# A change to a kernel

A Trainium2 kernel in raw Bass for eight cores. Each change is traced through the code before it is run; then its result is given, and at the end why.

## The inputs

From the reference program:

~~~python
D_MODEL = 1024
BATCH = 2
SEQ = 8192
DEPTH = 1
PLE_DIM = 256
N_HEADS = 4
NOPE_DIM = 128
ROPE_DIM = 64
V_DIM = 128
QK_DIM = NOPE_DIM + ROPE_DIM
Q_LORA = 256
KV_LORA = 128
ATTN_WIDTH = N_HEADS * V_DIM
CONV_WIDTH = D_MODEL - ATTN_WIDTH
CONV_K = 3
ROPE_THETA = 10000.0
RMS_EPS = 1e-6
Q_BLOCK = 128
NEG_INF = -1e30
IN_WIDTHS = (Q_LORA, KV_LORA, ROPE_DIM, ATTN_WIDTH,
             CONV_WIDTH, CONV_WIDTH, CONV_WIDTH, CONV_WIDTH)
IN_TOTAL = Q_LORA + KV_LORA + ROPE_DIM + ATTN_WIDTH + 4 * CONV_WIDTH
def setup_inputs(seed: int = 0) -> dict:
    key = jax.random.key(seed)
    ks = jax.random.split(key, 20)
    f32 = jnp.float32
    def nrm(k, shape, fan_in):
        return jax.random.normal(k, shape, f32) * (fan_in ** -0.5)
    def gain(k, n):
        return 1.0 + 0.02 * jax.random.normal(k, (DEPTH, n), f32)
    x = jax.random.normal(ks[0], (BATCH, SEQ, D_MODEL), f32)
    p = jax.random.normal(ks[1], (DEPTH, BATCH, SEQ, PLE_DIM), f32)
    positions = jnp.broadcast_to(jnp.arange(SEQ, dtype=jnp.int32)[None, :], (BATCH, SEQ))
    return {
        "x": x,
        "p": p,
        "positions": positions,
        "g_in": gain(ks[2], D_MODEL),
        "w_in": nrm(ks[3], (DEPTH, D_MODEL, IN_TOTAL), D_MODEL),
        "g_cq": gain(ks[4], Q_LORA),
        "w_uq": nrm(ks[5], (DEPTH, Q_LORA, N_HEADS * QK_DIM), Q_LORA),
        "g_ckv": gain(ks[6], KV_LORA),
        "w_ukv": nrm(ks[7], (DEPTH, KV_LORA, N_HEADS * (NOPE_DIM + V_DIM)), KV_LORA),
        "g_q": gain(ks[8], QK_DIM),
        "g_k": gain(ks[9], QK_DIM),
        "conv_w": nrm(ks[10], (DEPTH, CONV_K, CONV_WIDTH), CONV_K),
        "g_oa": gain(ks[11], ATTN_WIDTH),
        "g_oc": gain(ks[12], CONV_WIDTH),
        "w_o": nrm(ks[13], (DEPTH, D_MODEL, D_MODEL), D_MODEL),
        "w_pl": nrm(ks[14], (DEPTH, PLE_DIM, D_MODEL), PLE_DIM),
        "w_plg": nrm(ks[15], (DEPTH, D_MODEL, D_MODEL), D_MODEL),
        "g_pl": gain(ks[16], D_MODEL),
    }
~~~

## The kernel

This version passes the check below. Parts that the changes do not touch are left out, as marked.

~~~python
import math
import numpy as np
import concourse.bass as bass
import concourse.mybir as mybir
from concourse.bass_utils import run_bass_kernel_spmd
F32 = mybir.dt.float32
BF16 = mybir.dt.bfloat16
I32 = mybir.dt.int32
AF = mybir.ActivationFunctionType
ALU = mybir.AluOpType
AX = mybir.AxisListType
NEG = -30000.0
WARM = 8
EPS = 1e-6
NXT = 3
NPT = 6
NG = 16
NT = 64
NM = 4
TWO_PI = 2.0 * math.pi
SIN_SCALE = TWO_PI * (1.0 - 2e-6)
class Tally:
    def __init__(self, nc, table):
        self.nc, self.table = nc, table
        self.sems, self.total, self.marks = {}, {}, {}
    def _sem(self, name):
        if name not in self.sems:
            self.sems[name] = self.nc.alloc_semaphore(name)
            self.total[name] = 0
        return self.sems[name]
    def sig(self, name, *key, by=1):
        sem = self._sem(name)
        self.total[name] += by
        assert (name, key) not in self.marks, (name, key)
        self.marks[(name, key)] = self.total[name]
        return sem, by
    def dma(self, name, *key):
        return self.sig(name, *key, by=16)
    def on(self, name, *key):
        sem = self._sem(name)
        if self.table is None:
            return sem, 1
        return sem, self.table[(name, key)]
def weave(items, skew, live):
    todo, now, since, out = list(items), [], skew, []
    while todo or now:
        if todo and len(now) < live and since >= skew:
            now.append([todo.pop(0), 0])
            since = 0
        for a in list(now):
            name, n = a[0][:-1], a[0][-1]
            out.append((name, a[1]))
            a[1] += 1
            if a[1] == n:
                now.remove(a)
        since += 1
    return out
def bc(ap, axis, n):
    a = ap.unsqueeze(axis)
    shp = list(a.shape)
    shp[axis] = n
    return a.broadcast_to(shp)
def flat(ap):
    return ap.rearrange("p a b -> p (a b)")
def kv_round(r):
    items = []
    if r < NG:
        items.append(("front", r, 8))
    if 0 <= r - 1 < NG:
        items.append(("a", r - 1, 12))
    if 0 <= r - 2 < NG:
        items.append(("b", r - 2, 14))
    return weave(items, 0, 3)
def jobs_in_round(r):
    return [(k, st) for k, st in kv_round(r) if (k[0] == "a" and st == 11) or (k[0] == "b" and st == 13)]
class Plan:
    pass
def build_once(table):
    nc = bass.Bass("TRN2", target_bir_lowering=False)
    T = Tally(nc, table)
    sig, on, dma = T.sig, T.on, T.dma
    D = {}
    def din(name, shape, dt=F32):
        D[name] = nc.dram_tensor(name, list(shape), dt, kind="ExternalInput").ap()
    din("x_kv", [8192, 1024])
    din("x_own", [16, 128, 1024])
    din("x_halo", [32, 1024])
# ... lines 88 to 107 left out
    out = nc.dram_tensor("out_own", [16, 128, 1024], F32, kind="ExternalOutput").ap()
# ... lines 109 to 111 left out
    def A(name, shape, dt):
        nb = size[dt]
        for d in shape[1:]:
            nb *= d
        off = pos[0]
        pos[0] += (nb + 63) // 64 * 64
        assert pos[0] <= nc.sbuf_top, (name, pos[0])
        return nc.alloc_sbuf_tensor_at(name, list(shape), dt, offset=off)
    bk = [nc.alloc_psum_tensor("bk%d" % i, [128, 512], F32) for i in range(8)]
    def bkb(i):
        return bk[i][:].bitcast(BF16)
    w_own = A("w_own", [128, 8, 2816], BF16)
    w_kv = A("w_kv", [128, 8, 192], BF16)
    w_uq = A("w_uq", [128, 2, 768], BF16)
    w_uk = A("w_uk", [128, 4, 128], BF16)
# ... lines 127 to 132 left out
    idf = A("idf", [128, 128], F32)
    idb = A("idb", [128, 128], BF16)
    maskb = A("maskb", [128, 8, 128], BF16)
    invf = A("invf", [128, 32], F32)
    g_in_pp = A("s_g_in_pp", [128, 8], F32)
# ... lines 138 to 141 left out
    gq_pp = A("gq_pp", [128, 1], F32)
    gk_pp = A("gk_pp", [128, 1], F32)
    gqk_pp = A("gqk_pp", [128, 1], F32)
    g_ckv_b = A("g_ckv_b", [128, 128], F32)
    g_kr_b = A("g_kr_b", [128, 64], F32)
    g_qr_b = A("g_qr_b", [128, 64], F32)
    epsb = A("epsb", [128, 1], F32)
    b192 = A("b192", [128, 1], F32)
    zerob = A("zerob", [128, 1], F32)
    ones_bf = A("ones_bf", [128, 128], BF16)
    ones_f = A("ones_f", [128, 1], F32)
    cosQ = A("cosQ", [128, 16, 32], F32)
    sinQ = A("sinQ", [128, 16, 32], F32)
    xThalo = A("xThalo", [128, 8, 16, 2], BF16)
    QpT = A("QpT", [128, 4, 512], BF16)
    QrT = A("QrT", [128, 2, 4, 512], BF16)
    sza = A("sza", [128, 4, 512], BF16)
    ycT = A("ycT", [128, 4, 512], BF16)
    poso_i = A("poso_i", [128, 16], I32)
    region = pos[0]
    xt = [A("xt%d" % i, [128, 1024], F32) for i in range(NXT)]
    cosK = A("cosK", [128, 64, 32], F32)
    sinK = A("sinK", [128, 64, 32], F32)
    wsts = [A("wst", [128, 1504], F32), A("wst_b", [128, 1504], F32)]
    over = pos[0]
    masks_f = A("masks_f", [128, 8, 128], F32)
    posk_i = A("posk_i", [128, 64], I32)
    xh_f = A("xh_f", [32, 1024], F32)
    posf = A("posf", [128, 64], F32)
    ang = A("ang", [128, 64, 32], F32)
    tu = [A("tu0", [128, 2048], F32), A("tu1", [128, 2048], F32)]
    tn = [A("tn0", [128, 2048], I32)] * 2
    hj = A("hj", [32, 1024], BF16)
    hs = A("hs", [32, 1], F32)
    hb = A("hb", [32, 1024], BF16)
    pos[0] = over
    xb = [A("xb0", [128, 1024], BF16), A("xb1", [128, 1024], BF16)]
    sqj = A("sqj", [128, 1024], BF16)
    xTg = [A("xTg0", [128, 8, 512], BF16), A("xTg1", [128, 8, 512], BF16)]
    ssqx = [A("ssqx0", [128, 4], F32), A("ssqx1", [128, 4], F32)]
    rstdx = [A("rstdx0", [128, 4], F32), A("rstdx1", [128, 4], F32)]
    csts = [A("cst0", [128, 4, 192], F32), A("cst1", [128, 4, 192], F32)]
    scr = A("scr", [128, 768], F32)
    sqk = A("sqk", [128, 4, 512], BF16)
    ssqc = A("ssqc", [128, 4], F32)
    ssqps = [A("ssqp0", [128, 4], F32), A("ssqp1", [128, 4], F32)]
    rstdc = A("rstdc", [128, 4], F32)
    vtmp = A("vtmp", [128, 4, 128], F32)
    ssqkn = A("ssqkn", [128, 4, 4], F32)
    krg = A("krg", [128, 4, 64], F32)
    ra = A("ra", [128, 4, 64], F32)
    rb = A("rb", [128, 4, 64], F32)
    krd = A("krd", [128, 4, 128], BF16)
    pos[0] = region
    w_o = A("s_w_o", [128, 8, 1024], BF16)
    w_plg = A("s_w_plg", [128, 8, 1024], BF16)
    w_pl = A("s_w_pl", [128, 2, 1024], BF16)
# ... lines 199 to 268 left out
        jobs.append((D["w_uq"][c * 128:(c + 1) * 128, :], 768, [(w_uq[:, c, :], 0, 768)], g_cq_pp[:, c:c + 1]))
    NJ = len(jobs)
    epi_jobs = [(D["w_o"], w_o, c, g_o_pp) for c in range(8)] + [(D["w_plg"], w_plg, c, g_pl_pp) for c in range(8)]
    epi_jobs += [(D["w_pl"], w_pl, c, None) for c in range(2)]
    NE = len(epi_jobs)
    def epi_job_engine(k):
        return "act" if epi_jobs[k][3] is not None and k % 2 else "dve"
    def key_blocks(m):
        return 16 * m + 16
    def c0_of(m, kb):
        r = kb - 16 * m
        return 0 if r < 0 else (r // 4) * 128
    def it_of(m, h, kb):
        return h * key_blocks(m) + kb
    L1_ORDER = weave([("l1", s, 6) for s in range(4)], 1, 2)
    CZ_ORDER = weave([("cq", 0, 10)] + [("za", s, 3) for s in range(4)], 2, 3)
    Q_ORDER = weave([("q", s, 10) for s in range(4)], 4, 2)
    CONV_ORDER = weave([("cv", j, 12) for j in range(4)], 5, 2)
    EPI_ORDER = weave([("ep", s, 18) for s in range(4)], 8, 2)
    def sync_program(sp):
        def ld_x(t):
            if t >= NXT:
                sp.wait_ge(*on("sqx", t - NXT))
                sp.wait_ge(*on("xb", t - NXT))
            sp.dma_start(out=xt[t % NXT][:], in_=D["x_kv"][t * 128:(t + 1) * 128, :]).then_inc(*dma("xin%d" % (t % NXT), t))
        def ld_job(k):
            if k >= NJ:
                return
            if k >= 2:
                sp.wait_ge(*on("wjob", k - 2))
            elif k == 0:
                sp.wait_ge(*on("Aabs"))
            src, n = jobs[k][0], jobs[k][1]
            sp.dma_start(out=wsts[k % 2][:, 0:n], in_=src).then_inc(*dma("wst%d" % (k % 2), k))
        for t in range(NXT):
            ld_x(t)
        for dst, src in ((idf, D["ident"]), (invf, D["inv_freq"].partition_broadcast(128)), (posk_i, D["pos_kv"]),
                         (poso_i, D["pos_own"]), (g_in_pp, D["g_in_pp"]), (g_pl_pp, D["g_pl_pp"]),
                         (g_o_pp, D["g_o_pp"]), (g_cq_pp, D["g_cq_pp"]), (cw, D["conv_wT"]),
                         (gq_pp, D["g_q"][0:128].rearrange("(p o) -> p o", o=1)),
                         (gk_pp, D["g_k"][0:128].rearrange("(p o) -> p o", o=1)),
                         (g_ckv_b, D["g_ckv"].partition_broadcast(128)),
                         (g_kr_b, D["g_k"][128:192].partition_broadcast(128)),
                         (g_qr_b, D["g_q"][128:192].partition_broadcast(128))):
            sp.dma_start(out=dst[:], in_=src).then_inc(*dma("const", dst.name))
        sp.dma_start(out=masks_f[:], in_=D["masks"]).then_inc(*dma("late", "masks"))
        sp.dma_start(out=xh_f[:], in_=D["x_halo"]).then_inc(*dma("late", "halo"))
        for hf in range(2):
            if hf:
                sp.wait_ge(*on("w_kv", hf - 1))
            sp.dma_start(out=wsts[0][:, 0:768].rearrange("p (c n) -> p c n", c=4),
                         in_=D["w_in"][hf * 512:(hf + 1) * 512, 256:448].rearrange("(c p) n -> p c n", p=128)
                         ).then_inc(*dma("wst0", "kv", hf))
        sp.wait_ge(*on("w_kv", 1))
        sp.dma_start(out=wsts[0][:, 0:1024], in_=D["w_ukv"]).then_inc(*dma("wst0", "ukv"))
        ld_job(0)
        ld_job(1)
        ld_x(NXT)
        nj = 0
        for r in range(NG + 2):
            for (kind, G), st in kv_round(r):
                if kind == "front" and st % 2 == 0 and 4 * G + st // 2 + 1 < NT:
                    t = 4 * G + st // 2 + 1
                    if t + NXT < NT:
                        ld_x(t + NXT)
                elif (kind == "a" and st == 11) or (kind == "b" and st == 13):
                    ld_job(nj + 2)
                    nj += 1
        for m in range(NM):
            for (_, s), st in L1_ORDER:
                if st == 0:
                    t = 4 * m + s
                    if m == 0 and s == 0:
                        sp.wait_ge(*on("KrT", NG - 1))
                        sp.wait_ge(*on("krd", NG - 1))
                    if m > 0 and s < 2:
                        sp.wait_ge(*on("fin", 4 * m - 1, 1))
                    if s >= 2:
                        sp.wait_ge(*on("sqo", t - 2))
                        sp.wait_ge(*on("xob", t - 2))
                    sp.dma_start(out=xos[s % 2][:], in_=D["x_own"][t]).then_inc(*dma("xo%d" % (s % 2), t))
            if m == 0:
                sp.wait_ge(*on("ycT", 0, 3))
                for k in range(NE):
                    if k >= 4:
                        sp.wait_ge(*on("epi_" + epi_job_engine(k - 4), k - 4))
                    src, _, c, _ = epi_jobs[k]
                    sp.dma_start(out=wst2[k % 4][:], in_=src[c * 128:(c + 1) * 128, :]).then_inc(
                        *dma("w2_%d" % (k % 4), k))
            for (_, s), st in EPI_ORDER:
                t = 4 * m + s
                if st == 0:
# ... lines 361 to 363 left out
                    if s >= 2:
                        sp.wait_ge(*on("x1", t - 2, 1))
                        sp.wait_ge(*on("pb16", t - 2))
                    sp.dma_start(out=xrs[s % 2][:], in_=D["x_own"][t]).then_inc(*dma("xr%d" % (s % 2), t))
                    sp.dma_start(out=pfs[s % 2][:], in_=D["p_own"][t]).then_inc(*dma("p%d" % (s % 2), t))
                elif st == 17:
                    sp.wait_ge(*on("fin", t, 1))
                    sp.dma_start(out=out[t], in_=outst[t % 2][:]).then_inc(*dma("out%d" % (t % 2), t))
        sp.wait_ge(*on("out0", 14))
        sp.wait_ge(*on("out1", 15))
    def tensor_program(pe):
        pe.wait_ge(*on("idb"))
        pe.wait_ge(*on("hb"))
        for c in range(8):
            ins = pe.transpose(out=bkb(0).rearrange("p (c t) -> p c t", c=8)[:, c, 0:32],
                               in_=hb[:, c * 128:(c + 1) * 128], identity=idb[0:32, 0:32])
        ins.then_inc(*sig("htr"))
        pe.wait_ge(*on("wst0", "ukv"))
        wukv = wsts[0][:, 0:1024].rearrange("p (h n) -> p h n", h=4)
        for h in range(4):
            ins = pe.transpose(out=bk[1][:, h * 128:(h + 1) * 128], in_=wukv[:, h, 0:128], identity=idf[:])
        ins.then_inc(*sig("uktr"))
        def front(G, st):
            if st % 2:
                t = 4 * G + st // 2
                pe.wait_ge(*on("xb", t))
                if t >= 2:
                    pe.wait_ge(*on("xTg", t - 2))
                elif t == 0:
                    pe.wait_ge(*on("xThalo"))
                else:
                    pe.wait_ge(*on("Aabs"))
                dst = bkb(t % 2).rearrange("p (c t) -> p c t", c=8)
                for c in range(8):
                    ins = pe.transpose(out=dst[:, c, :], in_=xb[t % 2][:, c * 128:(c + 1) * 128], identity=idb[:])
                ins.then_inc(*sig("xtr", t))
        def back_a(G, st):
            if st < 2:
                for tq in (2 * st, 2 * st + 1):
                    pe.wait_ge(*on("xTg", 4 * G + tq))
                    if G == 0:
                        pe.wait_ge(*on("w_kv", 1))
                    elif tq % 2 == 0:
                        pe.wait_ge(*on("cst", G - 1, tq + 1))
                    pcv = bk[2 + tq // 2][:, (tq % 2) * 192:(tq % 2) * 192 + 192]
                    for c in range(8):
                        ins = pe.matmul(pcv, lhsT=xTg[G % 2][:, c, tq * 128:(tq + 1) * 128], rhs=w_kv[:, c, :],
                                        start=c == 0, stop=c == 7)
                    ins.then_inc(*sig("cvmm", G, tq))
            elif st == 10:
                pe.wait_ge(*on("Vp", G))
                if G:
                    pe.wait_ge(*on("KcT", G - 1))
                dst = bkb(6).rearrange("p (c t) -> p c t", c=8)
                for tq in range(4):
                    ins = pe.transpose(out=dst[:, tq, :], in_=Vp[:, 4 * G + tq, :], identity=idb[:])
                ins.then_inc(*sig("vtr", G))
        def back_b(G, st):
# ... lines 422 to 432 left out
            elif st == 12:
                pe.wait_ge(*on("krd", G))
                if G:
                    pe.wait_ge(*on("KrT", G - 1))
                dst = bkb(7).rearrange("p (c t) -> p c t", c=8)
                for tq in range(4):
                    ins = pe.transpose(out=dst[:, tq, :], in_=krd[:, tq, :], identity=idb[:])
                ins.then_inc(*sig("ktr", G))
        for r in range(NG + 2):
            for (kind, G), st in kv_round(r):
                if kind == "front":
                    front(G, st)
                elif kind == "a":
                    back_a(G, st)
                else:
                    back_b(G, st)
        def warm(bank):
            for _ in range(WARM):
                pe.matmul(bk[bank][:, :], lhsT=idb[:], rhs=w_o[:, 0, 0:512], start=True, stop=True)
        for m in range(NM):
            for (_, s), st in L1_ORDER:
                if st == 4:
# ... lines 455 to 460 left out
                    else:
                        pe.wait_ge(*on("xTg", NT - 2 + s))
                    dst = bkb(s % 2).rearrange("p (c t) -> p c t", c=8)
                    for c in range(8):
                        ins = pe.transpose(out=dst[:, c, :], in_=xobs[s % 2][:, c * 128:(c + 1) * 128],
                                           identity=idb[:])
                    ins.then_inc(*sig("xotr", t))
            for (kind, s), st in CZ_ORDER:
# ... lines 469 to 483 left out
                elif kind == "cq" and st == 8:
                    pe.wait_ge(*on("cqn", m))
                    if m == 0:
                        pe.wait_ge(*on("sqk", NT - 1))
                    else:
                        pe.wait_ge(*on("sgm", 4 * m - 1, 1))
                    dst = bkb(4).rearrange("p (c s t) -> p c s t", c=2, s=4)
                    for q in range(4):
                        for c2 in range(2):
                            ins = pe.transpose(out=dst[:, c2, q, :], in_=cqn[:, q, c2 * 128:(c2 + 1) * 128],
                                               identity=idb[:])
                    ins.then_inc(*sig("cqtr", m))
                elif kind == "za" and st == 0:
# ... lines 497 to 499 left out
                    elif m == 0:
                        pe.wait_ge(*on("sqk", NT - 1))
                        pe.wait_ge(*on("KcT", NG - 1))
                    else:
# ... lines 504 to 508 left out
            for (_, s), st in Q_ORDER:
# ... lines 510 to 523 left out
                elif st == 8:
# ... lines 525 to 529 left out
                    elif s == 1:
                        pe.wait_ge(*on("sza", m, 2))
                    dst = bkb(4 + par).rearrange("p (c t) -> p c t", c=8)
                    for h in range(4):
                        pe.transpose(out=dst[:, h, :], in_=qnbs[par][:, h, :], identity=idb[:])
                    for h in range(4):
                        ins = pe.transpose(out=dst[:, 4 + h, :], in_=qrbs[par][:, h, :], identity=idb[:])
                    ins.then_inc(*sig("qtr", t))
            for h in range(4):
# ... lines 539 to 547 left out
            CB, CC, CX, ZC = 768, 1280, 1792, 2304
# ... lines 549 to 592 left out
            def scores(h, kb):
# ... lines 594 to 610 left out
                if r >= 0:
                    ins = pe.matmul(ps[:, c0:c0 + 128], lhsT=idb[:], rhs=maskb[:, (c0 // 128 % 2) * 4 + r % 4, :],
                                    start=False, stop=True)
                ins.then_inc(*sig("s", m, it))
            def rowsums(h):
                pe.wait_ge(*on("racc", m, it_of(m, h, nk - 1)))
                for q in range(4):
                    ins = pe.matmul(bk[6][:, q * 4 + h:q * 4 + h + 1], lhsT=racc[h % 2][:, q * 128:(q + 1) * 128],
                                    rhs=ones_f[:], start=True, stop=True)
                ins.then_inc(*sig("rsmm", m, h))
# ... lines 621 to 636 left out
            for (_, s), st in EPI_ORDER:
# ... lines 638 to 648 left out
                elif st == 5:
                    pe.wait_ge(*on("yb", t))
                    if s:
                        pe.wait_ge(*on("yaT", t - 1))
                    dst = bkb(7).rearrange("p (c t) -> p c t", c=8)
                    for c in range(4):
                        ins = pe.transpose(out=dst[:, c, :], in_=yb[:, c * 128:(c + 1) * 128], identity=idb[:])
                    ins.then_inc(*sig("ytr", t))
                elif st in (6, 7):
# ... lines 658 to 675 left out
                elif st == 10:
                    pe.wait_ge(*on("x1b", t))
                    if s:
                        pe.wait_ge(*on("x1T", t - 1))
                    dst = bkb(2).rearrange("p (c t) -> p c t", c=8)
                    for c in range(8):
                        ins = pe.transpose(out=dst[:, c, :], in_=x1b[:, c * 128:(c + 1) * 128], identity=idb[:])
                    ins.then_inc(*sig("x1tr", t))
                elif st == 11:
# ... lines 685 to 687 left out
                    else:
                        pe.wait_ge(*on("OTb", m, 3))
                    dst = bkb(5).rearrange("p (c t) -> p c t", c=8)
                    for c in range(2):
                        ins = pe.transpose(out=dst[:, 4 + c, :], in_=pb16[:, c * 128:(c + 1) * 128], identity=idb[:])
                    ins.then_inc(*sig("ptr", t))
                elif st in (12, 14):
# ... lines 695 to 709 left out
                        pe.wait_ge(*on("gmul", t, 0))
                    for c in range(2):
                        ins = pe.matmul(bk[5][:, :], lhsT=pTt[:, c, :], rhs=w_pl[:, c, n * 512:(n + 1) * 512],
                                        start=c == 0, stop=c == 1)
                    ins.then_inc(*sig("plmm", t, n))
    def scalar_program(act):
        act.wait_ge(*on("zerob"))
        for k in range(2):
            act.wait_ge(*on("tab", "k", k))
            tab = (sinK, cosK)[k]
            act.activation(out=flat(tab[:]), in_=tu[k][:], func=AF.Sin, scale=SIN_SCALE, bias=zerob[:]).then_inc(
                *sig("ropeK", k))
        act.wait_ge(*on("late", "halo"))
        act.activation(out=hj[:], in_=xh_f[:], func=AF.Square, accum_out=hs[:]).then_inc(*sig("hs", 0))
        act.wait_ge(*on("hs", 0))
        act.activation(out=hs[:], in_=hs[:], func=AF.Ln, scale=1.0 / 1024, bias=epsb[0:32]).then_inc(*sig("hs", 1))
        act.wait_ge(*on("hs", 1))
        act.activation(out=hs[:], in_=hs[:], func=AF.Exp, scale=-0.5, bias=zerob[0:32]).then_inc(*sig("hs", 2))
        act.wait_ge(*on("xThalo"))
        def square_x(t):
            act.wait_ge(*on("xin%d" % (t % NXT), t))
            if t:
                act.wait_ge(*on("sqx", t - 1))
            act.activation(out=sqj[:], in_=xt[t % NXT][:], func=AF.Square,
                           accum_out=ssqx[t // 4 % 2][:, t % 4:t % 4 + 1]).then_inc(*sig("sqx", t))
        def back_a(G, st):
            gp = G % 2
            if st == 2:
                act.wait_ge(*on("sqx", 4 * G + 3))
                act.activation(out=rstdx[gp][:], in_=ssqx[gp][:], func=AF.Ln, scale=1.0 / 1024,
                               bias=epsb[:]).then_inc(*sig("lnx", G))
                act.wait_ge(*on("lnx", G))
                act.activation(out=rstdx[gp][:], in_=rstdx[gp][:], func=AF.Exp, scale=-0.5,
                               bias=zerob[:]).then_inc(*sig("rstdx", G))
            elif st in (3, 4):
                for tq in (2 * st - 6, 2 * st - 5):
                    act.wait_ge(*on("cvmm", G, tq | 1))
                    if tq == 0:
                        act.wait_ge(*on("rstdx", G))
                        if G >= 2:
                            act.wait_ge(*on("vtmp", G - 2))
                            act.wait_ge(*on("krg", G - 2))
                    pcv = bk[2 + tq // 2][:, (tq % 2) * 192:(tq % 2) * 192 + 192]
                    act.activation(out=csts[gp][:, tq, :], in_=pcv, func=AF.Copy,
                                   scale=rstdx[gp][:, tq:tq + 1]).then_inc(*sig("cst", G, tq))
            elif st == 7:
                act.wait_ge(*on("ssqc", G))
                if G:
                    act.wait_ge(*on("vtmp", G - 1))
                act.activation(out=rstdc[:], in_=ssqc[:], func=AF.Ln, scale=1.0 / 128, bias=epsb[:]).then_inc(
                    *sig("lnc", G))
                act.wait_ge(*on("lnc", G))
                act.activation(out=rstdc[:], in_=rstdc[:], func=AF.Exp, scale=-0.5, bias=zerob[:]).then_inc(
                    *sig("rstdc", G))
            elif st == 11:
                act.wait_ge(*on("vtr", G))
                act.copy(out=KcT[:, G * 512:(G + 1) * 512].rearrange("p (a b) -> p a b", a=4),
                         in_=bkb(6).rearrange("p (c t) -> p c t", c=8)[:, 0:4, :]).then_inc(*sig("KcT", G))
        def back_b(G, st):
            if st in (2, 4, 6, 8):
                tq = st // 2 - 1
                n = 4 * G + tq
                act.wait_ge(*on("knope", n))
                if tq == 0 and G:
                    act.wait_ge(*on("ssqk", G - 1))
                act.activation(out=sqk[:, tq, :], in_=bk[4 + tq % 2][:, :], func=AF.Square).then_inc(*sig("sqk", n))
            elif st == 11:
                act.wait_ge(*on("ssqkn", G))
                rk = rstdk[:, 4 * G:4 * G + 4, :]
                act.activation(out=rk, in_=ssqkn[:], func=AF.Ln, scale=1.0 / 192, bias=epsb[:]).then_inc(
                    *sig("lnk", G))
                act.wait_ge(*on("lnk", G))
                act.activation(out=rk, in_=rk, func=AF.Exp, scale=-0.5, bias=b192[:]).then_inc(*sig("rstdk", G))
            elif st == 13:
                act.wait_ge(*on("ktr", G))
                hp = 0 if G < 8 else 64
                col0 = (G % 8) * 512
                act.copy(out=KrT[hp:hp + 64, col0:col0 + 512].rearrange("p (a b) -> p a b", a=4),
                         in_=bkb(7).rearrange("p (c t) -> p c t", c=8)[hp:hp + 64, 0:4, :]).then_inc(*sig("KrT", G))
        square_x(0)
        for r in range(NG + 2):
            for (kind, G), st in kv_round(r):
                if kind == "front":
                    if st % 2 == 0 and 4 * G + st // 2 + 1 < NT:
                        square_x(4 * G + st // 2 + 1)
                elif kind == "a":
                    back_a(G, st)
                else:
                    back_b(G, st)
        act.wait_ge(*on("krd", NG - 1))
        act.wait_ge(*on("ssqkn", NG - 1))
        act.wait_ge(*on("wjob", NJ - 1))
        act.wait_ge(*on("ktr", NG - 1))
        def sigmoid(dst, src, name, *key):
            act.activation(out=dst, in_=src, func=AF.Exp, scale=-1.0, bias=zerob[:]).then_inc(*sig(name + "_e", *key))
            act.wait_ge(*on(name + "_e", *key))
            act.activation(out=dst, in_=dst, func=AF.Ln, scale=1.0, bias=ones_f[:]).then_inc(*sig(name + "_l", *key))
            act.wait_ge(*on(name + "_l", *key))
            act.activation(out=dst, in_=dst, func=AF.Exp, scale=-1.0, bias=zerob[:]).then_inc(*sig(name, *key))
        for m in range(NM):
            nk = key_blocks(m)
            for (_, s), st in L1_ORDER:
                t = 4 * m + s
                if st == 1:
# ... lines 814 to 816 left out
                    if s >= 2:
                        act.wait_ge(*on("xob", t - 2))
                    act.activation(out=sjs[s % 2][:], in_=xos[s % 2][:], func=AF.Square,
                                   accum_out=sos[s % 2][:]).then_inc(*sig("sqo", t))
                elif st == 2:
# ... lines 822 to 884 left out
            for (_, j), st in CONV_ORDER:
# ... lines 886 to 902 left out
                elif st == 11:
                    act.wait_ge(*on("gT", m, j))
                    act.activation(out=sqb4[:, j, :], in_=gT[:, j, :], func=AF.Square).then_inc(*sig("sqb4", m, j))
            act.wait_ge(*on("ycsum", m))
            act.activation(out=rbc[:], in_=bk[0][:, :], func=AF.Ln, scale=1.0 / 512, bias=epsb[:]).then_inc(
# ... lines 908 to 934 left out
            for (_, s), st in EPI_ORDER:
                t, par = 4 * m + s, s % 2
                if st == 3:
                    act.wait_ge(*on("o1", t))
                    if s >= 2:
                        act.wait_ge(*on("yb", t - 2))
                    act.activation(out=sjk[:, 0:512], in_=o1s[par][:], func=AF.Square,
                                   accum_out=sg1s[par][:]).then_inc(*sig("sg1", t, 0))
                    act.wait_ge(*on("sg1", t, 0))
# ... lines 944 to 954 left out
                elif st == 8:
                    act.wait_ge(*on("x1", t, 1))
                    act.activation(out=sjk[:], in_=x1s[par][:], func=AF.Square,
                                   accum_out=sg2s[par][:]).then_inc(*sig("sg2", t, 0))
                    act.wait_ge(*on("sg2", t, 0))
# ... lines 960 to 981 left out
    def vector_program(dve):
        def tt(out_, a, b, op):
            return dve.tensor_tensor(out=out_, in0=a, in1=b, op=op)
# ... lines 985 to 1009 left out
        dve.wait_ge(*on("late", "halo"))
        dve.wait_ge(*on("hs", 2))
        dve.tensor_scalar(out=hb[:], in0=xh_f[:], scalar1=hs[:], scalar2=None, op0=ALU.mult).then_inc(*sig("hb"))
        dve.wait_ge(*on("htr"))
        dve.tensor_copy(out=xThalo[:].rearrange("p c t h -> p c (t h)"),
                        in_=bkb(0).rearrange("p (c t) -> p c t", c=8)[:, :, 0:32]).then_inc(*sig("xThalo"))
        for hf in range(2):
            dve.wait_ge(*on("wst0", "kv", hf))
            tt(w_kv[:, hf * 4:(hf + 1) * 4, :], wsts[0][:, 0:768].rearrange("p (c n) -> p c n", c=4),
               bc(g_in_pp[:, hf * 4:(hf + 1) * 4], 2, 192), ALU.mult).then_inc(*sig("w_kv", hf))
        dve.wait_ge(*on("wst0", "ukv"))
        wukv = wsts[0][:, 0:1024].rearrange("p (h n) -> p h n", h=4)
        dve.tensor_copy(out=w_uk[:], in_=wukv[:, :, 0:128]).then_inc(*sig("w_uk"))
        dve.tensor_copy(out=w_uv[:], in_=wukv[:, :, 128:256]).then_inc(*sig("w_uv"))
        dve.wait_ge(*on("uktr"))
        dve.wait_ge(*on("gqk"))
        dve.tensor_scalar(out=Aabs[:].rearrange("p h n -> p (h n)"), in0=bk[1][:, :], scalar1=gqk_pp[:], scalar2=None,
                          op0=ALU.mult).then_inc(*sig("Aabs"))
        dve.wait_ge(*on("ropeK", 1))
        dve.wait_ge(*on("maskb"))
        def cast_x(t):
            dve.wait_ge(*on("xin%d" % (t % NXT), t))
            if t >= 2:
                dve.wait_ge(*on("xtr", t - 2))
            dve.tensor_copy(out=xb[t % 2][:], in_=xt[t % NXT][:]).then_inc(*sig("xb", t))
        def weight_job(k):
            if k >= NJ:
                return
            _, _, pieces, gain = jobs[k]
            dve.wait_ge(*on("wst%d" % (k % 2), k))
            for dst, lo, hi in pieces:
                ins = dve.tensor_scalar(out=dst, in0=wsts[k % 2][:, lo:hi], scalar1=gain, scalar2=None, op0=ALU.mult)
            ins.then_inc(*sig("wjob", k))
        def back_a(G, st):
            gp = G % 2
            cst = csts[gp]
            if st == 5:
                dve.wait_ge(*on("cst", G, 3))
                tt(scr[:], flat(cst[:]), flat(cst[:]), ALU.mult).then_inc(*sig("scr", G))
            elif st == 6:
                dve.wait_ge(*on("scr", G))
                if G:
                    dve.wait_ge(*on("lnc", G - 1))
                s3 = scr[:].rearrange("p (a b) -> p a b", a=4)
                dve.tensor_reduce(out=ssqps[gp][:], in_=s3[:, :, 128:192], axis=AX.X, op=ALU.add).then_inc(
                    *sig("ssqp", G))
                dve.tensor_reduce(out=ssqc[:], in_=s3[:, :, 0:128], axis=AX.X, op=ALU.add).then_inc(*sig("ssqc", G))
            elif st == 8:
                dve.wait_ge(*on("rstdc", G))
                tt(vtmp[:], cst[:, :, 0:128], bc(rstdc[:], 2, 128), ALU.mult).then_inc(*sig("vtmp", G))
            elif st == 9:
                dve.wait_ge(*on("vtmp", G))
                tt(Vp[:, 4 * G:4 * G + 4, :], vtmp[:], bc(g_ckv_b[:], 1, 4), ALU.mult).then_inc(*sig("Vp", G))
        def back_b(G, st):
            gp = G % 2
            if st == 9:
                dve.wait_ge(*on("sqk", 4 * G + 3))
                if G:
                    dve.wait_ge(*on("lnk", G - 1))
                dve.tensor_reduce(out=flat(ssqkn[:]), in_=sqk[:].rearrange("p a (h n) -> p (a h) n", h=4), axis=AX.X,
                                  op=ALU.add).then_inc(*sig("ssqk", G))
            elif st == 10:
                dve.wait_ge(*on("ssqk", G))
                tt(ssqkn[:], ssqkn[:], bc(ssqps[gp][:], 2, 4), ALU.add).then_inc(*sig("ssqkn", G))
        cast_x(0)
        nj = 0
        for r in range(NG + 2):
            for (kind, G), st in kv_round(r):
                if kind == "front" and st % 2 == 0:
                    if 4 * G + st // 2 + 1 < NT:
                        cast_x(4 * G + st // 2 + 1)
                elif kind == "front":
                    t = 4 * G + st // 2
                    dve.wait_ge(*on("xtr", t))
                    if G >= 2:
                        dve.wait_ge(*on("cvmm", G - 2, 3))
                    dve.tensor_copy(out=xTg[G % 2][:, :, (t % 4) * 128:(t % 4 + 1) * 128],
                                    in_=bkb(t % 2).rearrange("p (c t) -> p c t", c=8)).then_inc(*sig("xTg", t))
                elif kind == "a":
                    back_a(G, st)
                else:
                    back_b(G, st)
                if (kind == "a" and st == 11) or (kind == "b" and st == 13):
                    weight_job(nj)
                    nj += 1
        assert nj >= NJ
        dve.wait_ge(*on("krd", NG - 1))
        dve.wait_ge(*on("ktr", NG - 1))
        dve.wait_ge(*on("KrT", NG - 1))
        for m in range(NM):
            nk = key_blocks(m)
            for (_, s), st in L1_ORDER:
# ... lines 1102 to 1283 left out
                elif st == 11:
                    dve.wait_ge(*on("ptr", t))
                    if s:
                        dve.wait_ge(*on("plmm", t - 1, 1))
                    dve.tensor_copy(out=pTt[:], in_=bkb(5).rearrange("p (c t) -> p c t", c=8)[:, 4:6, :]).then_inc(
                        *sig("pTt", t))
                elif st in (14, 16):
                    n = st // 2 - 7
                    sl = slice(n * 512, (n + 1) * 512)
                    gt = gt_[:, sl]
                    dve.wait_ge(*on("plmm", t, n))
                    dve.wait_ge(*on("sgm", t, n))
                    tt(gt, bk[5][:, :], gt, ALU.mult).then_inc(*sig("gmul", t, n))
                    dve.wait_ge(*on("gmul", t, n))
                    if n == 0 and t >= 2:
                        dve.wait_ge(*on("out%d" % (t % 2), t - 2))
                    tt(outst[t % 2][:, sl], gt, x1[:, sl], ALU.add).then_inc(*sig("fin", t, n))
    def gpsimd_program(pool):
        def tt(out_, a, b, op):
            return pool.tensor_tensor(out=out_, in0=a, in1=b, op=op)
        pool.memset(epsb[:], EPS)
        pool.memset(b192[:], -0.5 * math.log(192.0))
        pool.memset(zerob[:], 0.0)
        pool.memset(ones_bf[:], 1.0)
        pool.memset(ones_f[:], 1.0)
        pool.memset(QrT[:], 0.0).then_inc(*sig("zerob"))
        pool.wait_ge(*on("const", g_qr_b.name))
        pool.tensor_copy(out=idb[:], in_=idf[:]).then_inc(*sig("idb"))
        pool.wait_ge(*on("late", "halo"))
        pool.tensor_copy(out=maskb[:], in_=masks_f[:]).then_inc(*sig("maskb"))
        pool.wait_ge(*on("ropeK", 1))
        pool.wait_ge(*on("hb"))
        for r in range(NG + 2):
            for (kind, G), st in kv_round(r):
                if kind != "b":
                    continue
                cst = csts[G % 2]
                cK = cosK[:, 4 * G:4 * G + 4, :]
                sK = sinK[:, 4 * G:4 * G + 4, :]
                if st == 0:
                    pool.wait_ge(*on("cst", G, 3))
                    tt(krg[:], cst[:, :, 128:192], bc(g_kr_b[:], 1, 4), ALU.mult).then_inc(*sig("krg", G))
                    pool.wait_ge(*on("krg", G))
                    tt(ra[:, :, 0:32], krg[:, :, 0:32], cK, ALU.mult)
                    tt(ra[:, :, 32:64], krg[:, :, 32:64], cK, ALU.mult)
                elif st == 1:
                    tt(rb[:, :, 0:32], krg[:, :, 32:64], sK, ALU.mult)
                    tt(rb[:, :, 32:64], krg[:, :, 0:32], sK, ALU.mult).then_inc(*sig("krb", G))
                elif st == 3:
                    pool.wait_ge(*on("krb", G))
                    if G:
                        pool.wait_ge(*on("ktr", G - 1))
                    tt(krd[:, :, 0:32], ra[:, :, 0:32], rb[:, :, 0:32], ALU.subtract)
                    tt(krd[:, :, 32:64], ra[:, :, 32:64], rb[:, :, 32:64], ALU.add).then_inc(*sig("krh", G))
                elif st == 5:
                    pool.wait_ge(*on("krh", G))
                    pool.tensor_copy(out=krd[:, :, 64:128], in_=krd[:, :, 0:64]).then_inc(*sig("krd", G))
        for m in range(NM):
            if m == 0:
                pool.wait_ge(*on("KrT", NG - 1))
                pool.wait_ge(*on("wjob", NJ - 1))
                pool.wait_ge(*on("ssqkn", NG - 1))
                pool.wait_ge(*on("xThalo"))
            else:
                pool.wait_ge(*on("fin", 4 * m - 1, 1))
            pool.tensor_copy(out=xTh[:, :, :, 0:2], in_=xThalo[:, :, 4 * m:4 * m + 4, :]).then_inc(*sig("halo", m))
    with nc.Block() as block:
        @block.tensor
        def _(pe):
            tensor_program(pe)
        @block.scalar
        def _(act):
            scalar_program(act)
        @block.vector
        def _(dve):
            vector_program(dve)
        @block.gpsimd
        def _(pool):
            gpsimd_program(pool)
        @block.sync
        def _(sp):
            sync_program(sp)
    return nc, T
def build_program():
    table = build_once(None)[1].marks
    return build_once(table)[0]
_CACHE = {}
def _get_program():
    if "nc" not in _CACHE:
        _CACHE["nc"] = build_program()
    return _CACHE["nc"]
def _host_inputs(x, p, positions, g_in, w_in, g_cq, w_uq, g_ckv, w_ukv, g_q, g_k, conv_w, g_oa, g_oc, w_o, w_pl,
# ... lines 1376 to 1396 left out
    for core in range(8):
# ... lines 1398 to 1406 left out
        def mk(r, target):
            return zero if r < target else (tri if r == target else full)
        masks = np.stack([mk(r, j) for r in range(4)] + [mk(r, 3 - j) for r in range(4)], axis=1)
        d = dict(shared)
        d.update(
            x_kv=x[b],
            x_own=f(xb_[blocks]),
            x_halo=f(halo.reshape(32, 1024)),
# ... lines 1415 to 1421 left out
def kernel(**inputs):
    in_maps, blocks_all = _host_inputs(**inputs)
    nc = _get_program()
    res = run_bass_kernel_spmd(nc, in_maps, core_ids=list(range(8)))
    out = np.empty((2, 64, 128, 1024), np.float32)
    for core in range(8):
        o = np.asarray(res.results[core]["out_own"]).reshape(16, 128, 1024)
        out[core // 4, blocks_all[core]] = o
    return out.reshape(2, 8192, 1024)
~~~

## The check

Each version is built for the chip and then run in the instruction-level simulator with its race detector on. The run must end, and the outputs must be finite and agree with the reference within bounds. A version can fail by a data race, a semaphore race, a deadlock, NaN or inf, wrong values, a read of memory that it has not written, or a refusal by the build. The simulator fills memory that was never written with NaN and refuses most reads of bytes that still belong to an earlier tile.

## Change 1, to the kernel above

~~~diff
--- before.py
+++ after.py
@@ -12,7 +12,7 @@
 NEG = -30000.0
 WARM = 8
 EPS = 1e-6
-NXT = 3
+NXB = 6
 NPT = 6
 NG = 16
 NT = 64
@@ -159,7 +159,7 @@
     ycT = A("ycT", [128, 4, 512], BF16)
     poso_i = A("poso_i", [128, 16], I32)
     region = pos[0]
-    xt = [A("xt%d" % i, [128, 1024], F32) for i in range(NXT)]
+    xb = [A("xb%d" % i, [128, 1024], BF16) for i in range(NXB)]
     cosK = A("cosK", [128, 64, 32], F32)
     sinK = A("sinK", [128, 64, 32], F32)
     wsts = [A("wst", [128, 1504], F32), A("wst_b", [128, 1504], F32)]
@@ -175,7 +175,6 @@
     hs = A("hs", [32, 1], F32)
     hb = A("hb", [32, 1024], BF16)
     pos[0] = over
-    xb = [A("xb0", [128, 1024], BF16), A("xb1", [128, 1024], BF16)]
     sqj = A("sqj", [128, 1024], BF16)
     xTg = [A("xTg0", [128, 8, 512], BF16), A("xTg1", [128, 8, 512], BF16)]
     ssqx = [A("ssqx0", [128, 4], F32), A("ssqx1", [128, 4], F32)]
@@ -286,11 +285,6 @@
     CONV_ORDER = weave([("cv", j, 12) for j in range(4)], 5, 2)
     EPI_ORDER = weave([("ep", s, 18) for s in range(4)], 8, 2)
     def sync_program(sp):
-        def ld_x(t):
-            if t >= NXT:
-                sp.wait_ge(*on("sqx", t - NXT))
-                sp.wait_ge(*on("xb", t - NXT))
-            sp.dma_start(out=xt[t % NXT][:], in_=D["x_kv"][t * 128:(t + 1) * 128, :]).then_inc(*dma("xin%d" % (t % NXT), t))
         def ld_job(k):
             if k >= NJ:
                 return
@@ -300,8 +294,6 @@
                 sp.wait_ge(*on("Aabs"))
             src, n = jobs[k][0], jobs[k][1]
             sp.dma_start(out=wsts[k % 2][:, 0:n], in_=src).then_inc(*dma("wst%d" % (k % 2), k))
-        for t in range(NXT):
-            ld_x(t)
         for dst, src in ((idf, D["ident"]), (invf, D["inv_freq"].partition_broadcast(128)), (posk_i, D["pos_kv"]),
                          (poso_i, D["pos_own"]), (g_in_pp, D["g_in_pp"]), (g_pl_pp, D["g_pl_pp"]),
                          (g_o_pp, D["g_o_pp"]), (g_cq_pp, D["g_cq_pp"]), (cw, D["conv_wT"]),
@@ -323,15 +315,10 @@
         sp.dma_start(out=wsts[0][:, 0:1024], in_=D["w_ukv"]).then_inc(*dma("wst0", "ukv"))
         ld_job(0)
         ld_job(1)
-        ld_x(NXT)
         nj = 0
         for r in range(NG + 2):
             for (kind, G), st in kv_round(r):
-                if kind == "front" and st % 2 == 0 and 4 * G + st // 2 + 1 < NT:
-                    t = 4 * G + st // 2 + 1
-                    if t + NXT < NT:
-                        ld_x(t + NXT)
-                elif (kind == "a" and st == 11) or (kind == "b" and st == 13):
+                if (kind == "a" and st == 11) or (kind == "b" and st == 13):
                     ld_job(nj + 2)
                     nj += 1
         for m in range(NM):
@@ -386,7 +373,7 @@
         def front(G, st):
             if st % 2:
                 t = 4 * G + st // 2
-                pe.wait_ge(*on("xb", t))
+                pe.wait_ge(*on("xin%d" % (t % NXB), t))
                 if t >= 2:
                     pe.wait_ge(*on("xTg", t - 2))
                 elif t == 0:
@@ -395,7 +382,7 @@
                     pe.wait_ge(*on("Aabs"))
                 dst = bkb(t % 2).rearrange("p (c t) -> p c t", c=8)
                 for c in range(8):
-                    ins = pe.transpose(out=dst[:, c, :], in_=xb[t % 2][:, c * 128:(c + 1) * 128], identity=idb[:])
+                    ins = pe.transpose(out=dst[:, c, :], in_=xb[t % NXB][:, c * 128:(c + 1) * 128], identity=idb[:])
                 ins.then_inc(*sig("xtr", t))
         def back_a(G, st):
             if st < 2:
@@ -727,10 +714,10 @@
         act.activation(out=hs[:], in_=hs[:], func=AF.Exp, scale=-0.5, bias=zerob[0:32]).then_inc(*sig("hs", 2))
         act.wait_ge(*on("xThalo"))
         def square_x(t):
-            act.wait_ge(*on("xin%d" % (t % NXT), t))
+            act.wait_ge(*on("xin%d" % (t % NXB), t))
             if t:
                 act.wait_ge(*on("sqx", t - 1))
-            act.activation(out=sqj[:], in_=xt[t % NXT][:], func=AF.Square,
+            act.activation(out=sqj[:], in_=xb[t % NXB][:], func=AF.Square,
                            accum_out=ssqx[t // 4 % 2][:, t % 4:t % 4 + 1]).then_inc(*sig("sqx", t))
         def back_a(G, st):
             gp = G % 2
@@ -786,6 +773,8 @@
                 col0 = (G % 8) * 512
                 act.copy(out=KrT[hp:hp + 64, col0:col0 + 512].rearrange("p (a b) -> p a b", a=4),
                          in_=bkb(7).rearrange("p (c t) -> p c t", c=8)[hp:hp + 64, 0:4, :]).then_inc(*sig("KrT", G))
+        act.wait_ge(*on("maskb"))
+        act.wait_ge(*on("w_kv", 1))
         square_x(0)
         for r in range(NG + 2):
             for (kind, G), st in kv_round(r):
@@ -1027,11 +1016,6 @@
                           op0=ALU.mult).then_inc(*sig("Aabs"))
         dve.wait_ge(*on("ropeK", 1))
         dve.wait_ge(*on("maskb"))
-        def cast_x(t):
-            dve.wait_ge(*on("xin%d" % (t % NXT), t))
-            if t >= 2:
-                dve.wait_ge(*on("xtr", t - 2))
-            dve.tensor_copy(out=xb[t % 2][:], in_=xt[t % NXT][:]).then_inc(*sig("xb", t))
         def weight_job(k):
             if k >= NJ:
                 return
@@ -1071,14 +1055,12 @@
             elif st == 10:
                 dve.wait_ge(*on("ssqk", G))
                 tt(ssqkn[:], ssqkn[:], bc(ssqps[gp][:], 2, 4), ALU.add).then_inc(*sig("ssqkn", G))
-        cast_x(0)
         nj = 0
         for r in range(NG + 2):
             for (kind, G), st in kv_round(r):
-                if kind == "front" and st % 2 == 0:
-                    if 4 * G + st // 2 + 1 < NT:
-                        cast_x(4 * G + st // 2 + 1)
-                elif kind == "front":
+                if kind == "front":
+                    if st % 2 == 0:
+                        continue
                     t = 4 * G + st // 2
                     dve.wait_ge(*on("xtr", t))
                     if G >= 2:
@@ -1301,6 +1283,14 @@
     def gpsimd_program(pool):
         def tt(out_, a, b, op):
             return pool.tensor_tensor(out=out_, in0=a, in1=b, op=op)
+        def ld_x(t):
+            if t >= NXB:
+                pool.wait_ge(*on("sqx", t - NXB))
+                pool.wait_ge(*on("xtr", t - NXB))
+            pool.dma_start(out=xb[t % NXB][:], in_=D["x_kv"][t * 128:(t + 1) * 128, :]).then_inc(
+                *dma("xin%d" % (t % NXB), t))
+        for t in range(NXB):
+            ld_x(t)
         pool.memset(epsb[:], EPS)
         pool.memset(b192[:], -0.5 * math.log(192.0))
         pool.memset(zerob[:], 0.0)
@@ -1315,6 +1305,10 @@
         pool.wait_ge(*on("hb"))
         for r in range(NG + 2):
             for (kind, G), st in kv_round(r):
+                if kind == "front" and st % 2 and 4 * G + st // 2 - 1 >= 0:
+                    t = 4 * G + st // 2 - 1 + NXB
+                    if t < NT:
+                        ld_x(t)
                 if kind != "b":
                     continue
                 cst = csts[G % 2]
~~~

### Trace

1. The hunks, in order.
- Constant: `NXT = 3` becomes `NXB = 6`.
- Allocation at `region`: three F32 `xt` tiles become six BF16 `xb` tiles. The old `xb0`, `xb1` after `over` go, so everything from `sqj` to `krd` moves down.
- Sync: `ld_x`, its prologue, `ld_x(NXT)` and the loop branch go.
- Tensor: `front` waits on `xin` instead of `xb` and reads `xb[t % NXB]`.
- Scalar: `square_x` reads `xb`; new waits on `maskb` and `w_kv`, 1 come before `square_x(0)`.
- Vector: `cast_x` and its calls go; even front stages do nothing.
- GpSimd: `ld_x` moves here, with a six-tile prologue and a call in odd front stages.

2. Space. `xt` took 3 x 4096 = 12288 bytes per partition; `xb` takes 6 x 2048 = 12288. `cosK`, `sinK`, `wsts` and `over` keep their offsets. The second part shrinks by 4096. No total grows.

3. New offsets from `over`. Setup tiles: `masks_f` 0-4096, `posk_i` 4096-4352, `xh_f` 4352-8448, `posf` 8448-8704, `ang` 8704-16896, `tu0` 16896-25088, `tu1` 25088-33280, `tn0` 33280-41472, `hj` 41472-43520, then `hs` and `hb`. Loop tiles: `sqj` 0-2048, `xTg0` 2048-10240, `xTg1` 10240-18432, `ssqx`/`rstdx` 18432-18688, `csts` 18688-24832, `scr` 24832-27904, `sqk` 27904-32000, small sums to 32256, `vtmp` 32256-34304, `ssqkn` to 34368, `krg`, `ra`, `rb`, `krd` to 38464. The overlaps differ from before, so each first writer needs a check.

4. Does `square_x(0)` overwrite `masks_f` too early? `sqj` now covers its first half. GpSimd reads it after `pool.wait_ge(*on("late", "halo"))`, whose mark is 32, so both late DMAs have landed in full. That copy signals `maskb`, and Scalar now has `act.wait_ge(*on("maskb"))` ahead of its first `sqj` write. Ordered.

5. `xTg0` covers the rest of `masks_f`, `posk_i`, `xh_f`, `posf` and part of `ang`. Vector writes it. Vector keeps `dve.wait_ge(*on("maskb"))` and `dve.wait_ge(*on("ropeK", 1))`. Scalar's read of `xh_f` finishes before `hs`, 2, which Vector awaited; Vector's own read signals `hb`, which PE awaits before `htr`, which Vector awaits. `posk_i`, `posf` and `ang` have no reader in the printed Scalar or GpSimd programs. The rope angle lines are left out, but `tab` precedes the `ropeK` that Vector awaits, so the angle chain ends first.

6. `xTg1` lies on `ang` and `tu0`; `ssqx`, `rstdx` and `csts` lie on `tu0`. Scalar read `tu0` and `tu1` for the two Sin tables earlier on its own queue, which is strict FIFO, and later waited on `hs` marks of subsequent instructions. `ssqx0` formerly sat at 22528, also inside `tu0`. Vector's `scr` and `vtmp` come after `ropeK`, 1. GpSimd's `krg`, `ra`, `rb`, `krd` now lie wholly in `tn0`; `pool.wait_ge(*on("ropeK", 1))` stands before the loop. No setup access is left open.

7. Is the new DMA legal? `pool.dma_start(out=xb[...], in_=D["x_kv"][...])` goes F32 to BF16, [128, 1024] on both sides. The Trainium skill's DMA page allows a cast only in a DMA issued from GpSimd, which this is. The prologue destinations at `region` do not meet the setup tiles after `over`, nor `cosK`, so six loads at the start are safe.

8. Trips of `ld_x`. With u = 4G + st//2 - 1: G=0, st=1 gives -1, skipped. G=0, st=3 gives u=0, t=6, slot 0. G=1, st=1 gives u=3, t=9, slot 3. G=14, st=5 gives u=57, t=63, slot 3. G=14, st=7 gives t=64, dropped. With the prologue's 0-5, every tile 0-63 is loaded exactly once, in order.

9. Can a reload hit a tile in use? `ld_x(6)` waits on `sqx`, 0 and `xtr`, 0: the two readers, Scalar's Square and the last of PE's eight transposes. Transposes are matmuls and complete in program order, so the last one's signal covers all eight. Vector no longer reads these tiles. Closed.

10. The semaphore `xin0` counts 16 for tile 0, 32 for tile 6, 48 for tile 12. The DMA page warns that two DMAs in flight on one semaphore can pass a wait early. Here tile 6 is issued only after `sqx`, 0 and `xtr`, 0, both of which follow their own wait for 16. One DMA per semaphore is in flight. All waiters on a value have passed before the next increment.

11. Deadlock, round 0 and the prelude. GpSimd waits `ropeK`, 1 and `hb` before its loop; neither needs tile 6. Scalar's new waits: `maskb` needs only constants and late loads; `w_kv`, 1 needs Vector after `xThalo` and Sync's two half loads, with Sync waiting on `w_kv`, 0. No `square_x` result is needed by these. Closed.

12. Deadlock in a middle round, r=5. `weave` with skew 0 starts front, a, b one step apart. GpSimd at front st=1 needs tile 19, done in round 4. At b st=0 it needs `cst`, (3,3), from round 4. At front st=3 it needs `xtr`, 20, which PE issues at front st=1, needing `xin` of tile 20, issued at u=14 in round 3. `sqx`, 20 is at round 4's front st=6. PE needs `krd`, 3 only at b st=12, while GpSimd gives it at b st=5; the `ld_x` between wait on PE front stages ahead of b st=12. Each wait points to an earlier place in the common order. At the end no loads remain. No cycle.

13. Waits that left with the removed blocks. PE's `xb` wait is replaced by `xin`. For PSUM, t=0 still waits `xThalo` for bank 0, t=1 `Aabs` for bank 1, and later tiles `xTg`, t-2, so bank reuse is covered. Vector's `xTg` write still waits `xtr`, t and, from G=2, `cvmm`, (G-2, 3). Sync lost its `sqx`/`xb` waits, but `ld_job(k)` has its own: `wjob`, k-2, or `Aabs` for k=0; `wsts[1]` is fresh for k=1.

14. Does the next phase overwrite `xb` while it is read? Sync's first own-tile load waits `KrT`, 15, which Scalar gives after `ktr`, 15, after all PE transposes and all its Squares. GpSimd waits `KrT`; Vector waits `ktr` and `KrT`; Scalar waits `ktr`. The shifted tiles are covered too: `KrT`, 15 follows the `ssqkn` and `krd` uses. The later layout is left out, yet these waits cover any placement of it.

15. Values. `square_x` now sums squares of rounded x, the same x that PE multiplies; the change is a rounding effect. `ssqx` still gets four columns before `lnx`, which waits `sqx`, 4G+3.

16. Weighing. The riskiest new access is `sqj` on top of `masks_f`, closed by `act.wait_ge(*on("maskb"))`; next is the slot reload, closed by the `sqx` and `xtr` waits. A leftover use of the old names in unseen lines cannot be excluded but nothing printed points to one. The forecast is that the version passes.

Verdict before the run: it passes the check (chance of passing: 88 in 100).

### Result

The version passed the check. It also gave the right result on a Trainium2 chip.

## Why change 1 passed

A near version failed with a data race:

~~~text
RaceCondition: Single-core race (core 0)
WRITE(sqj_102) without proper synchronization with prior op READ(masks_f_91) which is Pool instruction #18, but this WRITE is only synchronized with Pool instructions through #17.
Prior Instruction I-16784 :  PL TensorCopy out=[dt.bfloat16@maskb_55_set:[[1024, 128], [1, 1024]]] in=[dt.float32@masks_f_91_set:[[1024, 128], [1, 1024]]]  update:S[maskb]++1
Current Instruction I-8375 : ACT Activation out=[dt.bfloat16@sqj_102_set:[[1024, 128], [1, 1024]], dt.float32@ssqx0_105_set:[[4, 128], [1, 1]]] in=[dt.bfloat16@xb0_81_set:[[1024, 128], [1, 1024]], 0, 1, 0] func=ActivationFunctionType.Square  update:S[sqx]++1
~~~

From that version to this one:

~~~diff
--- before.py
+++ after.py
@@ -774,4 +774,6 @@
                 act.copy(out=KrT[hp:hp + 64, col0:col0 + 512].rearrange("p (a b) -> p a b", a=4),
                          in_=bkb(7).rearrange("p (c t) -> p c t", c=8)[hp:hp + 64, 0:4, :]).then_inc(*sig("KrT", G))
+        act.wait_ge(*on("maskb"))
+        act.wait_ge(*on("w_kv", 1))
         square_x(0)
         for r in range(NG + 2):
~~~

The break that the near version shows comes from the move of `sqj`. With `xb` gone after `over`, `sqj` starts at `over` and lies on the first 2048 bytes of `masks_f`. Pool reads that tile in `pool.tensor_copy(out=maskb[:], in_=masks_f[:])`, and Scalar writes `sqj` first in `square_x(0)`.

In the kernel before the change the first half of `masks_f` lay under `xb0`. Its writer was Vector's `cast_x`, which stood behind `dve.wait_ge(*on("maskb"))`. `sqj` then began 4096 bytes further on, past `masks_f`. The bytes now have a writer on another engine, and Vector's wait does not hold Scalar.

`act.wait_ge(*on("maskb"))` before `square_x(0)` supplies the order. The near version lacks the two added waits. The message names exactly this pair: the write of `sqj_102` by ACT against the read of `masks_f_91` by Pool instruction #18, the copy that updates `maskb`, with ACT synchronized only through #17. The deciding rule comes from the message: a write must be synchronized with the prior read of the same bytes on another engine.

The run does not show a separate need for `act.wait_ge(*on("w_kv", 1))`. No run of a version with only the `maskb` wait is shown.

The trace in hindsight. Step 4 decided it: it puts `sqj` on the first half of `masks_f` and closes the pair with the `maskb` wait, which the near version's message confirms. The byte offsets in step 3 and the tile indices in step 8 recount correctly.

Step 14 does not show why "these waits cover any placement of it" holds for `wsts`. Sync's first own-tile load waits only on `KrT` and `krd`, 15; Sync has no wait on `wjob`, `NJ - 1`, but the order over `wsts` can come through `KrT`, 15. That signal follows `ssqkn`, 15, which Vector gives after the first 31 of its 32 job slots, so it covers every weight job if `NJ` is at most 31. The job list and the later layout are left out in part, so this part rested on unseen lines. The pass settles the doubt for the actual layout, as it does step 16's about old names in unseen lines.

To carry over. When removing a tile moves later tiles in a hand-overlaid SBUF region, list which old tile each one now covers, and check that its first writer's own engine is ordered after the last reader of those bytes.
